# A change to a kernel

A Trainium2 kernel in Tile. Each change is traced through the code before it is run; then its result is given, and at the end why.

## The inputs

From the reference program:

~~~python
D_MODEL = 1024
BATCH = 1
SEQ = 1024
DEPTH = 1
FOX_HEADS = 8
FOX_HEAD_DIM = 128
FOX_WIDTH = FOX_HEADS * FOX_HEAD_DIM
FOX_BLOCK = 128
GDN_HEADS = 8
GDN_HEAD_K = 128
GDN_HEAD_V = 128
GDN_K_WIDTH = GDN_HEADS * GDN_HEAD_K
GDN_V_WIDTH = GDN_HEADS * GDN_HEAD_V
GDN_CONV = 4
GDN_CONV_CH = 2 * GDN_K_WIDTH + GDN_V_WIDTH
GDN_CHUNK = 64
D_FF = 2816
FFN_CONV = 3
EPS = 1e-6
IN_SIZES = (FOX_WIDTH, FOX_WIDTH, FOX_WIDTH, FOX_HEADS,
            GDN_K_WIDTH, GDN_K_WIDTH, GDN_V_WIDTH, GDN_HEADS, GDN_HEADS, GDN_V_WIDTH,
            D_MODEL, D_MODEL)
D_IN = sum(IN_SIZES)
kernel_name = "fox_gdn_parallel_hybrid_convffn"
_drawn_inputs = setup_inputs
def setup_inputs(seed: int = 0) -> dict:
    key = jax.random.key(seed)
    ks = jax.random.split(key, 20)
    L, D = DEPTH, D_MODEL
    nrm = jax.random.normal
    x = nrm(ks[0], (BATCH, SEQ, D), jnp.float32)
    norm_mix = 1.0 + 0.05 * nrm(ks[1], (L, D), jnp.float32)
    w_in = nrm(ks[2], (L, D, D_IN), jnp.float32) * D ** -0.5
    fox_f_bias = 3.0 + 0.5 * nrm(ks[3], (L, FOX_HEADS), jnp.float32)
    gdn_conv_w = nrm(ks[4], (L, GDN_CONV, GDN_CONV_CH), jnp.float32) * GDN_CONV ** -0.5
    gdn_a_log = jnp.log(jax.random.uniform(ks[5], (L, GDN_HEADS), jnp.float32, 1.0, 16.0))
    dt = jnp.exp(jax.random.uniform(ks[6], (L, GDN_HEADS), jnp.float32, math.log(1e-3), math.log(1e-1)))
    gdn_dt_bias = dt + jnp.log(-jnp.expm1(-dt))
    gdn_norm = 1.0 + 0.05 * nrm(ks[7], (L, GDN_HEAD_V), jnp.float32)
    w_branch_fox = nrm(ks[8], (L, FOX_WIDTH, D), jnp.float32) * FOX_WIDTH ** -0.5
    w_branch_gdn = nrm(ks[9], (L, GDN_V_WIDTH, D), jnp.float32) * GDN_V_WIDTH ** -0.5
    w_out = nrm(ks[10], (L, D, D), jnp.float32) * D ** -0.5
    norm_ffn = 1.0 + 0.05 * nrm(ks[11], (L, D), jnp.float32)
    w_up = nrm(ks[12], (L, D, 2 * D_FF), jnp.float32) * D ** -0.5
    ffn_conv_w = nrm(ks[13], (L, FFN_CONV, 2 * D_FF), jnp.float32) * FFN_CONV ** -0.5
    w_down = nrm(ks[14], (L, D_FF, D), jnp.float32) * D_FF ** -0.5
    norm_final = 1.0 + 0.05 * nrm(ks[15], (D,), jnp.float32)
    return {"x": x, "norm_mix": norm_mix, "w_in": w_in, "fox_f_bias": fox_f_bias,
            "gdn_conv_w": gdn_conv_w, "gdn_a_log": gdn_a_log, "gdn_dt_bias": gdn_dt_bias,
            "gdn_norm": gdn_norm, "w_branch_fox": w_branch_fox, "w_branch_gdn": w_branch_gdn,
            "w_out": w_out, "norm_ffn": norm_ffn, "w_up": w_up, "ffn_conv_w": ffn_conv_w,
            "w_down": w_down, "norm_final": norm_final}
def setup_inputs(seed=0):
    import zlib
    import numpy as np
    out = dict(_drawn_inputs(seed))
    spreads = {}
    factors = {'gdn_norm': 3.276}
    for name, (base, spread) in spreads.items():
        noise = np.random.default_rng([zlib.crc32(name.encode()), seed]).standard_normal(out[name].shape)
        drawn = base * np.exp(spread * noise) if base else spread * noise
        out[name] = __import__('jax').numpy.asarray(drawn.astype(out[name].dtype))
    for name, factor in factors.items():
        out[name] = (out[name] * factor).astype(out[name].dtype)
    return out
~~~

## The kernel

This version passes the check below. Parts that the changes do not touch are left out, as marked.

~~~python
from contextlib import ExitStack, nullcontext
import numpy as np
import concourse.bass as bass
import concourse.tile as tile
from concourse import mybir
from concourse.masks import make_identity
F32 = mybir.dt.float32
F32R = mybir.dt.float32r
AF = mybir.ActivationFunctionType
ALU = mybir.AluOpType
AX = mybir.AxisListType
PSUM = bass.MemoryType.PSUM
DRAM = bass.MemoryType.DRAM
P = 128
S = 1024
D = 1024
KD = D // P
NT = S // P
H = 8
NB = S // P
Q = P // 2
# ... lines 22 to 26 left out
NEG = -1e30
NVG = 4
VGW = 262
QSCALE = 128.0 ** -0.5
def take(gen, n):
    for _ in range(n):
# ... lines 33 to 42 left out
    out, live = [None] * len(gens), list(range(len(gens)))
# ... lines 44 to 52 left out
def finish(gen):
    for _ in gen:
        pass
DONE = object()
# ... lines 57 to 61 left out
EARLY = 4
class Block:
# ... lines 64 to 68 left out
    def split(self, hi, lo, src, lo_eng=None):
# ... lines 70 to 73 left out
    def operand(self, src, lo_eng=None):
# ... lines 75 to 89 left out
    def wsplit(self, src, lo_eng=None):
        wr = self.wload(src)
        return [self.operand(wr[:, 512 * i:512 * (i + 1)], lo_eng) for i in range(2)]
    def dense(self, src, ah, al, w=None):
# ... lines 94 to 126 left out
    def strassen(self, jobs, blk, lead=(), pace=1, first=None, later=None, then=None):
# ... lines 128 to 186 left out
        left, right = slice(0, 512), slice(512, 1024)
# ... lines 188 to 200 left out
        else:
            a = bank()
            yield from product(a, next(ops), blk["11"], True)
        p1 = None if summed(0) else copied("x1", a)
        for i, (_, _, done) in enumerate(jobs):
            c1 = chunk("c1")
            if summed(i):
                nc.scalar.copy(c1[:, left], summed(i))
            else:
                b = bank()
                yield from product(b, next(ops), blk["21"], True)
                v.tensor_tensor(c1[:, left], b, p1, ALU.add)
            advance()
            yield from product(a, next(ops), blk["t2"], False)
# ... lines 215 to 217 left out
            p7 = product(d, next(ops), blk["t3"], True)
            for _ in range(6 if i + 1 < len(lead) else 12):
                next(p7)
                yield
            advance()
            yield from product(a, next(ops), blk["t1"], False)
            w = copied("x3", a)
            yield from p7
            c2 = chunk("c2")
            v.tensor_tensor(c2[:, right], d, w, ALU.add)
            advance()
            if i + 1 < n:
                if i + 1 < len(lead):
                    a1 = lead[i + 1][0]
                else:
                    a1 = bank()
                    yield from product(a1, next(ops), blk["11"], True)
                p1 = None if summed(i + 1) else copied("x1", a1)
                advance()
            yield from product(a, next(ops), blk["22"], False)
            nc.scalar.copy(c1[:, right], a)
            rest.append(done(0, c1))
            advance()
            yield from product(d, next(ops), blk["t4"], False)
            v.tensor_tensor(c2[:, left], d, u, ALU.add)
            rest.append(done(1, c2))
# ... lines 244 to 246 left out
        if later is not None:
            later.extend(rest)
        else:
            for r in rest:
                finish(r)
    def blocks(self, pool, names):
        return {n: tuple(pool.tile([P, 4, 512], F32R, name=f"b{n}{x}") for x in "hl") for n in names}
    def block_sums(self, blk, x12, x22, sl, pool, first=None, pin=False):
# ... lines 255 to 261 left out
        t3 = temp()
        ins = v.tensor_tensor(t3, x22, x12, ALU.subtract)
        if pin:
            self.tc.keep_in_program_order(ins)
        put("t3", t3, v if first else g)
        t1 = temp()
        if first:
            v.tensor_tensor(t1, x12, first[0], ALU.subtract)
        else:
            hi, lo = parts("11")
            v.tensor_tensor(t1, x12, hi, ALU.subtract)
            v.tensor_tensor(t1, t1, lo, ALU.subtract)
        t2 = temp()
        v.tensor_tensor(t2, x22, t1, ALU.subtract)
        put("t1", t1, g)
        put("t2", t2, v if first else g)
        t4 = temp()
        if first:
            v.tensor_tensor(t4, first[1], t2, ALU.subtract)
        else:
            hi, lo = parts("21")
            v.tensor_tensor(t4, hi, t2, ALU.subtract)
            v.tensor_tensor(t4, t4, lo, ALU.add)
        put("t4", t4, v if first else g)
    def conv_halves(self, c, w):
        nc, n = self.nc, w.shape[-1]
        ts = []
        for j in range(2):
            t = self.ms.tile([P, 512], F32, tag="cv" if self.ncv else self.ms_tag, bufs=self.ncv or self.nms, name="cv")
            nc.scalar.activation(t, c[:, 512 * j:512 * (j + 1)], AF.Copy, scale=w[:, n - 1:n])
            ts.append(t)
            yield
            for s in range(1, n):
                lo = 0 if j else s
                nc.vector.scalar_tensor_tensor(t[:, lo:], c[:, 512 * j + lo - s:512 * (j + 1) - s], w[:, n - 1 - s:n - s],
                                               t[:, lo:], op0=ALU.mult, op1=ALU.add)
# ... lines 298 to 301 left out
    def rsqrt(self, out, x, mul, add):
# ... lines 303 to 308 left out
        elif n > 1:
            nh = nh.to_broadcast([out.shape[0], n])
        nc.gpsimd.tensor_tensor(out, out, nh, ALU.pow)
    def run(self):
        tc = self.tc
        def pool(stack, name, **kw):
            return stack.enter_context(tc.tile_pool(name=name, bufs=1, reuse_waits="tile", **kw))
        with ExitStack() as ctx:
            self.cp = ctx.enter_context(tc.tile_pool(name="const", bufs=1))
            self.dr = ctx.enter_context(tc.tile_pool(name="scratch", bufs=1, space=DRAM))
            self.constants()
            ctx.enter_context(tc.manual_schedule(engines={mybir.EngineType.PE}))
            psum, left, right = ExitStack(), ExitStack(), ExitStack()
# ... lines 322 to 326 left out
                    self.acc = pool(psum, "ps_acc", space=PSUM)
                self.ms = pool(psum, "ps_ms", space=PSUM)
                self.nms, self.nmm, self.ms_tag, self.ncv = small, mm, "ms", conv
            banks(8)
            blk = self.blocks(pool(right, "hn", side="right"), ("11", "21", "22", "t4"))
            self.st = pool(right, "stream", side="right")
            blk = self.head_in(blk, right)
            banks(2, 4, 2)
            self.wt = pool(right, "weights", side="right")
            self.nw = 4
            self.sx = pool(right, "sums", side="right")
            self.cx = pool(right, "outputs", side="right")
            self.nc_ = 3
# ... lines 340 to 346 stand in the diff
            self.z = []
            def merge_pools():
                left.close()
                self.wt = pool(ctx, "weights2")
                for half, stack in ((1, left), (0, zs)):
# ... lines 352 to 358 stand in the diff
            self.nms, self.ms_tag = 4, "b"
            self.br.append(pool(bs, "br1"))
            def merge_last():
                so.close()
# ... lines 363 to 368 stand in the diff
            blk.update(self.blocks(pool(first, "hn2a", side="right"), ("11", "21")))
            jobs, lead, ready = self.mix_out(blk, zs, lambda: pool(left, "hn2t"))
            self.sx = self.cx = pool(left, "sums2")
            self.nc_ = 3
            rest = []
            def down_inputs():
                first.close()
                return pool(right, "down_in", side="right")
            def down_main():
                left.close()
                return pool(left, "down")
            down = self.ffn_down(down_inputs, down_main, blk["22"])
            self.ffn_up(pool(left, "up"), jobs, blk, lead, ready, rest, down)
            for r in rest:
                finish(r)
            psum.close()
            self.mm = pool(psum, "ps_mm3", space=PSUM)
            finish(down)
            left.close()
            right.close()
            psum.close()
    def constants(self):
# ... lines 391 to 397 left out
        nc.gpsimd.affine_select(out=self.tri, in_=self.tri, compare_op=ALU.is_ge, fill=0.0, base=0,
                                pattern=[[1, P]], channel_multiplier=-1)
# ... lines 400 to 403 left out
    def parameters(self):
        nc, a, cp = self.nc, self.a, self.cp
        def load(name, shape, src):
            t = cp.tile(shape, F32, name=name)
            self.tc.keep_in_program_order(nc.sync.dma_start(t, src))
# ... lines 409 to 414 left out
        self.fb = load("fb", [P, H], a["fox_f_bias"].partition_broadcast(P))
        self.al = load("al", [P, H], a["gdn_a_log"].partition_broadcast(P))
        self.db = load("db", [P, H], a["gdn_dt_bias"].partition_broadcast(P))
# ... lines 418 to 431 left out
    def head_in(self, blk, right):
        tc, nc, a = self.tc, self.nc, self.a
        self.vd = self.dr.tile([S, D], F32, name="vd")
        self.sm = self.cp.tile([P, NT, 24], F32, name="sm")
        with tc.tile_pool(name="hin", bufs=1) as pool, ExitStack() as px:
            xp = px.enter_context(tc.tile_pool(name="xin", bufs=1))
            blk = dict(blk, **self.blocks(pool, ("12",)))
            def part(k, t):
                hi, lo = blk[f"{k // 4 + 1}{t // 4 + 1}"]
                sl = slice(t % 4 * P, (t % 4 + 1) * P)
                return hi[:, k % 4, sl], lo[:, k % 4, sl]
            def wgroup(g, eng):
                wh = pool.tile([P, KD * VGW], F32R, tag="vwh", bufs=2, name="vwh")
                wl = pool.tile([P, KD * VGW], F32R, tag="vwl", bufs=2, name="vwl")
                raw, cuts = [], [slice(q * 2 * VGW, (q + 1) * 2 * VGW) for q in range(4)]
                def high(q, pin):
                    raw.append(pool.tile([P, 2 * VGW], F32, tag="vwr", bufs=4, name="vwr"))
# ... lines 449 to 468 left out
            def rows(g, t, wh, wl):
                ps = self.small()
                o = ps[:, 0:VGW]
                for k in range(KD):
                    w_h, w_l = wh[:, k * VGW:(k + 1) * VGW], wl[:, k * VGW:(k + 1) * VGW]
                    hi, lo = part(k, t)
                    nc.tensor.matmul(o, hi, w_h, start=(k == 0), stop=False)
                    nc.tensor.matmul(o, hi, w_l, start=False, stop=False)
                    nc.tensor.matmul(o, lo, w_h, start=False, stop=(k == KD - 1))
                ev = pool.tile([P, VGW], F32, tag="vev", bufs=4, name="vev")
                nc.scalar.copy(ev, o)
                lo = 0
                if g == 0:
                    nc.vector.tensor_copy(self.sm[:, t, :], ev[:, 0:24])
                    lo = 24
                c0 = g * VGW + lo - 24
                nc.sync.dma_start(self.vd[t * P:(t + 1) * P, c0:c0 + VGW - lo], ev[:, lo:VGW])
            def columns(xn, t):
                tsl = slice(t % 4 * P, (t % 4 + 1) * P)
                for g in range(2):
# ... lines 489 to 495 left out
                    hi, lo = blk[f"{g + 1}{t // 4 + 1}"]
                    self.split(hi[:, :, tsl], lo[:, :, tsl], tmp)
            def whole(n, sl):
                t = pool.tile([P, 4, P], F32, tag="tw", bufs=2, name="tw")
                hi, lo = blk[n]
                nc.gpsimd.tensor_tensor(t, hi[:, :, sl].bitcast(F32), lo[:, :, sl].bitcast(F32), ALU.add)
                return t
            def warm(n):
                ps = self.small()
                for _ in range(n):
# ... lines 506 to 508 left out
            def xload():
                t = len(xs)
                xs.append(xp.tile([P, D], F32, tag="x", bufs=3, name="xt"))
# ... lines 512 to 516 left out
            for t in range(NT):
                xn = self.norm_rows(xs[t], xp, "x")
                if t == 0:
                    group = wgroup(0, nc.vector)
                    w0 = next(group)
                if t + 2 < NT:
                    xload()
                columns(xn, t)
                if t:
                    rows(0, t - 1, *w0)
                else:
                    finish(group)
                    warm(8)
                if t == NT - 2:
                    group = wgroup(1, nc.vector)
                    w1 = next(group)
                    finish(params)
# ... lines 534 to 540 stand in the diff
                    group = wgroup(g, nc.gpsimd)
                    w1 = next(group)
                w = w1
                finish(group)
                take(scalars, 1)
                for t in range(NT):
                    rows(g, t, *w)
                    if (g, t) == (2, 0):
                        self.pin = True
                        self.early = [self.wload(a["w_gdn"][i * H]) for i in range(2)]
                        self.pin = False
                    if t % 4 == 2 and g < 3:
                        sl = slice((2 * (g - 1) + t // 4) * P, (2 * (g - 1) + t // 4 + 1) * P)
                        self.block_sums(blk, whole("12", sl), whole("22", sl), sl, pool, pin=True)
        return {k: v for k, v in blk.items() if k != "12"}
    def scalars(self):
        tc, nc = self.tc, self.nc
        cp = self.cp
        def tl(name, h=H):
            return cp.tile([P, h, NT], F32, name=name)
# ... lines 561 to 563 left out
        def bc(x, h=H):
            return x.unsqueeze(2).to_broadcast([P, h, NT])
# ... lines 566 to 568 left out
        self.rows_d = self.dr.tile([2 * H * NT, P], F32, name="rows")
        with tc.tile_pool(name="scal", bufs=1) as pool:
            def tw(name):
                return pool.tile([P, 2 * H, NT], F32, name=name)
# ... lines 573 to 602 left out
            for t in range(1, NT):
# ... lines 604 to 621 left out
            nc.sync.dma_start(self.rows_d, rT)
        self.dump("gc", self.gc)
        self.dump("rows", self.rows_d)
    def row(self, pool, i, tag, bufs, tiles=slice(0, NT)):
        r = pool.tile([P, (tiles.stop - tiles.start) * P], F32, tag=tag, bufs=bufs, name=tag)
        self.nc.sync.dma_start(
            r, self.rows_d[i * NT + tiles.start:i * NT + tiles.stop, :].rearrange("t c -> (t c)").partition_broadcast(P))
        return r
    def project(self, blk, fox_pool):
        tc, nc, a = self.tc, self.nc, self.a
        dr, cp = self.dr, self.cp
        def spill(name, n=H):
            return [dr.tile([P, S], F32, name=f"{name}{h}") for h in range(n)]
# ... lines 635 to 638 left out
        self.q_d, self.k_d, self.gz_d = (spill(n) for n in ("qd", "kd", "gzd"))
# ... lines 640 to 645 left out
        halves = (slice(0, 512), slice(512, 1024))
        def conv(i, h):
            def gen(_, c):
                ts = yield from self.conv_halves(c, self.cw[:, i * H + h])
                r = pool.tile([P, S], F32, tag="r", bufs=4, name="r")
# ... lines 651 to 655 left out
                if all((j, h) in tiles for j in range(3)):
                    queue.append(products(h))
            return gen
        def spilled(dst):
            def gen(_, c):
# ... lines 661 to 663 left out
        def gate(e):
            def gen(_, c):
                for _ in range(3):
# ... lines 667 to 672 left out
        def gz(h):
            def gen(_, c):
                th = []
                for sl in halves:
                    th.append(self.small())
# ... lines 678 to 683 left out
        def products(h):
# ... lines 685 to 693 left out
                    t = pool.tile([P, 512], F32, tag="sp", bufs=3, name="sp")
# ... lines 695 to 708 left out
            def decay(g):
                t = gr[g].rearrange("p (n c) -> p n c", n=4)
                nc.gpsimd.affine_select(out=t, in_=t, compare_op=ALU.is_ge, fill=NEG, base=0,
                                        pattern=[[0, 4], [1, P]], channel_multiplier=-1)
# ... lines 713 to 729 left out
                    t = pool.tile([P, 512], F32, tag="sp", bufs=3, name="sp")
# ... lines 731 to 762 left out
        tiles, queue = {}, []
# ... lines 764 to 772 left out
        heads, wait, inv, prep, fox, left = 0, 24, None, None, None, len(jobs) * 84
        with ExitStack() as ix:
            for i, _ in enumerate(self.strassen(jobs, blk, pace=3)):
# ... lines 776 to 778 left out
                if heads < H:
                    if not queue:
                        wait = 24
                    elif wait:
                        wait -= 1
                    elif next(queue[0], DONE) is DONE:
# ... lines 785 to 789 left out
                elif inv is None:
# ... lines 791 to 795 left out
                    inv = self.inverse(ix.enter_context(tc.tile_pool(name="inv", bufs=1, reuse_waits="tile")))
                    begin, steps = left, 0
                elif prep is None:
                    if (begin - left) * INVERSE_STEPS >= (begin - 360) * steps:
                        steps += 1
                        if not take(inv, 1):
                            ix.close()
                            finish(sums)
                            prep = self.prepare_lead(ix.enter_context(tc.tile_pool(name="prep", bufs=1, reuse_waits="tile")))
                elif fox is None:
                    if left % 16 == 0 and not take(prep, 1):
                        ix.close()
                        ws.close()
                        fox = self.fox_first(fox_pool())
                        take(fox, 1)
                elif left in (180, 156) or left < 120 and left % 12 == 0:
                    take(fox, 1)
            finish(fox)
# ... lines 814 to 819 left out
    def inverse(self, ip):
# ... lines 821 to 829 left out
        for _ in range(3):
# ... lines 831 to 836 left out
        for s in range(2):
            sl = slice(s * Q, (s + 1) * Q)
            nc.vector.tensor_scalar(br[sl], ps[sl, sl], -1.0, None, op0=ALU.mult)
        for _ in range(4):
            yield
        for r in range(8):
            yield
            sl = slice(8 * r, 8 * r + 8)
# ... lines 845 to 848 left out
        for m in range(Q):
            n = m + 1
            for c0, c1 in inverse_pieces(m):
                r = c1 - c0
                tv = self.ms.tile([P, 512], F32, tag="cv", bufs=self.ncv, name="invt")[:, 0:r * n]
                tv = tv.rearrange("p (c i) -> p c i", c=r)
                tc.keep_in_program_order(
                    nc.vector.tensor_tensor(tv, z[:, m:n, 0:n].to_broadcast([P, r, n]),
                                            z[:, m, c0:c1].unsqueeze(2).to_broadcast([P, r, n]), ALU.mult))
                nc.vector.tensor_tensor(z[:, c0:c1, 0:n], z[:, c0:c1, 0:n], tv, ALU.add)
                yield
            if n % 16 == 0:
                sl = slice(n - 16, n)
                nc.gpsimd.affine_select(out=z[:, sl], in_=z[:, sl], compare_op=ALU.is_ge, fill=0.0, base=n - 16,
                                        pattern=[[1, 16], [-1, Q]], channel_multiplier=0)
                nc.sync.dma_start(self.x_d[sl].rearrange("m n i -> n m i"), z[0:Q, sl])
        for r in range(4):
            sl = slice(16 * r, 16 * r + 16)
# ... lines 867 to 877 left out
    def prepare_merge(self, pool):
# ... lines 879 to 881 left out
        for br in range(2):
            for k in range(4):
                for c in range(0, 512, 256):
# ... lines 885 to 887 left out
                    for half in range(2):
                        self.tc.keep_in_program_order(
                            nc.sync.dma_start(t[:, half], cut(a["w_branch"][KD * br + 4 * half + k])))
# ... lines 891 to 896 left out
    def prepare_lead(self, pool):
        nc, a = self.nc, self.a
        self.lead_d = [self.dr.tile([P, 1024], F32, name=f"lead{i}") for i in range(13)]
        left, right = slice(0, 512), slice(512, 1024)
        def load(src):
            t = pool.tile([P, 1024], F32, tag="raw", bufs=3, name="raw")
            nc.sync.dma_start(t, src)
            return t
        def parts(j, src):
            t = pool.tile([P, 1024], F32R, tag="parts", bufs=4, name="parts")
            self.split(t[:, left], t[:, right], src)
# ... lines 908 to 910 left out
        parts(0, w1[:, left])
        parts(1, w1[:, right])
        yield
        self.weight_sums(w1[:, left], w1[:, right], w2[:, left], w2[:, right])
        for j, t in enumerate((w1[:, left], w2[:, left], w2[:, right], w1[:, right])):
            parts(9 + j, t)
        for j in range(1, 5):
            w = load(a["w_up"][2 * FF_ORDER[j]])
            yield
            parts(2 * j, w[:, left])
            if j < 4:
                parts(2 * j + 1, w[:, right])
    def fox_load(self, dst, src):
# ... lines 924 to 933 stand in the diff
            self.tc.keep_in_program_order(self.nc.scalar.copy(hi[:, sl], raw))
            self.nc.gpsimd.tensor_tensor(lo[:, sl], raw, hi[:, sl].bitcast(F32), ALU.subtract)
    def fox_values(self):
        raw = self.vl.bitcast(F32)
        self.nc.gpsimd.tensor_copy(self.vf, raw[:, 3::4, :])
# ... lines 939 to 998 stand in the diff
        last = 4 * half + 3
        queue = []
        def product():
            j, off, ops = queue.pop(0)
            for i, (v, p) in enumerate(ops):
                nc.tensor.matmul(yps[:, off:], v, p[:, off:] if j < last else p,
                                 start=(j == 0 and i == 0), stop=(j == last))
        for j in range(last + 1):
            t0 = max(j, 4 * half)
            off = (t0 - 4 * half) * P
            tp = self.small()
            for t in range(t0, last + 1):
                o = (t - 4 * half) * P
                nc.tensor.transpose(tp[:, o:o + P], pts[t][:, j * P:(j + 1) * P], self.ident)
            if j < last:
                ph = pool.tile([P, 512], F32R, tag="ph", bufs=4, name="ph")
                pl = pool.tile([P, 512], F32R, tag="pl", bufs=4, name="pl")
                self.split(ph[:, off:], pl[:, off:], tp[:, off:])
                queue.append((j, off, ((vh[:, j, :], ph), (vh[:, j, :], pl), (vl[:, j, :], ph))))
            else:
                pf = pool.tile([P, P], F32, tag="pf", bufs=2, name="pf")
                nc.scalar.copy(pf, tp[:, off:])
                queue.append((j, off, ((vf[:, half, :], pf),)))
            if j >= 3:
                product()
            if j == last:
                product()
            yield
        product()
        yield
        product()
        ye = pool.tile([P, 512], F32, tag="ye", bufs=1, name="ye")
# ... lines 1031 to 1061 stand in the diff
        if True:
            def view(t):
                return t.rearrange("p (n c) -> p n c", n=NB)
            def load(dst, src):
                tc.keep_in_program_order(nc.sync.dma_start(dst, src))
            def prep(h):
                def load_input(dst, src):
                    if h:
                        load(dst, src)
                    else:
                        nc.sync.dma_start(dst, src)
                def ld(tag, src, bufs=3):
                    t = pool.tile([P, NB, P], F32, tag=tag, bufs=bufs, name=tag)
                    load_input(t, view(src))
# ... lines 1076 to 1083 left out
                xt = pool.tile([P, NB, P], F32, tag="sxt", bufs=3, name="sxt")
# ... lines 1085 to 1095 left out
                for t, f in ((vb, self.brk), (kt, self.dkl)):
                    for sl in (slice(0, 4), slice(4, 8)):
# ... lines 1098 to 1112 left out
            def scan(h):
                xt, kt, kT, vb, aq, qd = ready.pop(h)
                o = self.so.tile([P, NB, P], F32, tag="so", bufs=3, name="so")
                sumo = self.so.tile([P, NB], F32, tag="sumo", bufs=3, name="sumo")
                st = None
                for n in range(NB):
                    us = self.acc.tile([P, 512], F32, tag="us", bufs=3, name="us")
                    r = vb[:, n, :]
                    if n:
                        nc.tensor.matmul(us[:, 0:P], kT[:, n, :], st, start=True, stop=True)
# ... lines 1123 to 1131 left out
                    if n:
                        nc.tensor.matmul(op, qd[:, n, :], st, start=True, stop=False)
                    nc.tensor.matmul(op, aq[:, n, :], u, start=(n == 0), stop=True)
                    if n < NB - 1:
                        nc.tensor.matmul(us[:, 2 * P:3 * P], kt[:, n, :], u, start=True, stop=True)
                        s2 = pool.tile([P, P], F32, tag="ss", bufs=6, name="ss")
                        if n:
                            nc.vector.scalar_tensor_tensor(s2, st, self.egl[:, h, n:n + 1], us[:, 2 * P:3 * P],
# ... lines 1140 to 1142 left out
                        st = s2
# ... lines 1144 to 1148 left out
            def columns(h):
                o, sumo = outs.pop(h)
                gz = self.so.tile([P, S], F32, tag="sgz", bufs=1, name="sgz")
# ... lines 1152 to 1159 left out
                for sl in (slice(0, 4), slice(4, 8)):
                    g_.tensor_tensor(o[:, sl], o[:, sl], rs[:, sl].unsqueeze(2).to_broadcast([P, 4, P]), ALU.mult)
                yield
                for g in range(2):
# ... lines 1164 to 1167 left out
                    sl = slice(g * 512, (g + 1) * 512)
# ... lines 1169 to 1176 left out
            def stream(s):
                prev = iter(())
                for h in range(s, H, 2):
                    finish(preps.pop(h))
                    for i, _ in enumerate(scan(h)):
# ... lines 1182 to 1188 left out
                    finish(prev)
                    prev = columns(h)
                for _ in range(0 if s else 3):
                    take(prev, 1)
                    yield
                self.last.append(prev)
            def merge_loads():
                for k, tag in enumerate(("skt", "skT", "svt", "saq")):
                    t = pool.tile([P, NB, P], F32, tag=tag, bufs=3, name=tag)
                    t = t.rearrange("p n c -> p (n c)")
                    for n, sl in (("a11", slice(0, 512)), ("b11", slice(512, 1024))):
                        load(t[:, sl], self.merge_source(0, n, k))
                    self.br_raw.append(t)
            self.last, self.br_raw = [], []
            fox = self.fox(fp, pool)
# ... lines 1204 to 1220 stand in the diff
                i += 1
            before_last()
            for s in streams:
                finish(s)
            take(self.last[1], 1)
    def merge_block(self, pool, br, name, k):
        tag, bufs = (name, 4) if name in ("a11", "b11", "b12", "b21", "b22") else ("wa", 6)
        t = pool.tile([P, 512], F32, tag=tag, bufs=bufs, name=name)
        if name[0] == "s":
            i, j = {"s2": (0, 0), "s3": (0, 1), "s4": (1, 0), "s1": (1, 1)}[name]
            self.nc.sync.dma_start(t, self.ms_d[br][k][i][:, 512 * j:512 * (j + 1)])
            return t
        self.nc.sync.dma_start(t, self.merge_source(br, name, k))
        return t
    def merge_source(self, br, name, k):
# ... lines 1236 to 1238 left out
        src = self.a["w_branch"][KD * br + 4 * row + k] if name[0] == "a" else (self.yf_d, self.yg_d)[br][4 * row + k]
        return src[:, col * 512:(col + 1) * 512]
# ... lines 1241 to 1245 left out
    def merge_first(self, pool):
        self.br, self.br_first = [pool], []
        for k, t in enumerate(self.br_raw):
# ... lines 1249 to 1252 left out
            self.br_first.append((kept, parts))
    def merge(self, last_pool):
# ... lines 1255 to 1257 left out
        def gate(br, half, e, t):
            gt = self.br[2].tile([P, 512], F32, tag="g", bufs=4, name="g")
            nc.sync.dma_start(gt, self.gt_d[KD * br + e][:, half * 512:(half + 1) * 512])
            z = self.z[half][e]
# ... lines 1262 to 1265 left out
        for br in range(2):
# ... lines 1267 to 1273 left out
            def sums2(k):
                b11, b12, b22 = (get(n, k) for n in ("b11", "b12", "b22"))
                v.tensor_tensor(b11, b12, b11, subtract)
                t2 = blocks["t2", k] = temp(1, "t2")
                v.tensor_tensor(t2, b22, b11, subtract)
                g.tensor_tensor(b12, b22, b12, subtract)
            def sums7(k):
                v.tensor_tensor(get("b21", k), get("b21", k), blocks["t2", k], subtract)
# ... lines 1282 to 1304 left out
            plan = (("a11", "b11", "a", None, after1), ("a12", "b21", "b", sums2, after2),
                    ("s2", "t2", "a", None, after6), ("s3", "b12", "b", sums7, after7),
# ... lines 1307 to 1309 left out
            for n, (wn, yn, tag, sums, after) in enumerate(plan):
                fresh = n in (0, 1, 3)
                if fresh:
                    banks[tag] = [self.mm.tile([P, 512], F32, tag=tag, bufs=4, name=tag) for _ in range(4)]
                ps, last = banks[tag], []
                for k in range(4):
                    if br == n == 0:
                        blocks["b11", k], (w, y) = self.br_first[k]
                    elif br == 0 and n == 1:
# ... lines 1319 to 1327 left out
                    else:
                        last.append((k, 4, y, w, fresh))
                for i in range(4):
                    for args in last:
                        self.half_product(ps[i], i, *args)
                    after(i, ps[i])
                if br == n == 0:
                    finish(self.last[1])
                    last_pool()
    def tile_product(self, o, i, k, nk, w, yh, yl, js=range(2)):
        sl = slice(i * P, (i + 1) * P)
        for lhs, part, first, last in ((yh, 0, True, False), (yh, 1, False, False), (yl, 0, False, True)):
            for j in js:
                self.nc.tensor.matmul(o[j], lhs[:, sl], w[j][part],
                                      start=(first and k == 0), stop=(last and k == nk - 1))
    def half_product(self, o, i, k, nk, w, y, first):
        sl = slice(i * P, (i + 1) * P)
        (w_h, w_l), (y_h, y_l) = w, y
        for n, (lhs, rhs) in enumerate(((y_h, w_h), (y_h, w_l), (y_l, w_h))):
            self.nc.tensor.matmul(o, lhs[:, sl], rhs, start=(first and k == 0 and n == 0),
                                  stop=(k == nk - 1 and n == 2), skip_group_check=True)
    def rows_product(self, ps, *operands):
        for i, o in enumerate(ps):
            self.tile_product(o, i, *operands)
            yield
    def mix_out(self, blk, z0, t_pool):
        tc, nc, a = self.tc, self.nc, self.a
        self.h_d = [self.dr.tile([P, D], F32, name=f"hd{t}") for t in range(NT)]
        halves = (slice(0, 512), slice(512, 1024))
        with tc.tile_pool(name="mo", bufs=1, side="right", reuse_waits="tile") as pool:
# ... lines 1358 to 1392 left out
            def rows(t, ps, ht):
# ... lines 1394 to 1400 left out
                def steps():
# ... lines 1402 to 1405 left out
                    else:
                        x12, x22 = transposed(xn, 0, t), transposed(xn, 1, t)
                        yield
                        first = [kept[t - 4, g] for g in range(2)] if t >= 6 else None
# ... lines 1410 to 1429 left out
            first = self.strassen_lead(5, blk, z[0:2], (z[4], z[5], z[6], z[2]), lead)
# ... lines 1431 to 1438 left out
    def ffn_up(self, pool, jobs, blk, lead, first, later, then):
# ... lines 1440 to 1449 left out
        def put_parts(n, k, t):
            hi = pool.tile([P, 512], F32R, tag="hy", bufs=3, name="hy")
# ... lines 1452 to 1489 left out
    def ffn_down(self, input_pool, main_pool, spare):
        nc, a = self.nc, self.a
        v, g = nc.vector, nc.gpsimd
        left, right = slice(0, 512), slice(512, 1024)
        inputs = input_pool()
        pool = nfin = ss = None
        held = []
# ... lines 1497 to 1528 left out
            t = pool.tile([P, 512], F32, tag="t2", bufs=2, name="t2")
# ... lines 1530 to 1546 left out
        def add(t, sl, x, eng=v):
# ... lines 1548 to 1557 left out
        def output(t, ot, side=slice(0, D)):
# ... lines 1559 to 1603 left out
        def operands(n, k):
            name, _, weights, _ = plan[n]
# ... lines 1606 to 1615 left out
        def product(n):
            _, tag, _, after = plan[n]
# ... lines 1618 to 1622 left out
            ps, last = banks[tag], []
# ... lines 1624 to 1703 left out
~~~

## The check

Each version is built for the chip and then run in the instruction-level simulator with its race detector on. The run must end, and the outputs must be finite and agree with the reference within bounds. A version can fail by a data race, a semaphore race, a deadlock, NaN or inf, wrong values, a read of memory that it has not written, or a refusal by the build. The simulator fills memory that was never written with NaN and refuses most reads of bytes that still belong to an earlier tile. Tile gives a tile its slot at its first write; tiles of one tag take their slots in the order in which the code first writes them, while other ready work may be reordered; a deadlock over slots is found when the kernel is built. The race detector takes semaphore waits and drains, with what follows from them, as order. Queue order serves between TensorE's matmuls and transposes, except in the row-tile case below; on another engine it does not order a compute instruction's write after an earlier compute instruction's read, whatever the distance. It also counts as data races, when nothing orders them, two engines on one PSUM bank and 32-partition quadrant, reads included; two matmuls from different row tiles of one tiling mode into one bank and quadrant; and two Pool instructions in which different Q7 cores both read or both write the same 16 partitions, the cores being counted from each operand's start partition. A wait on an engine's compute instruction covers its earlier compute instructions. Most reads of SBUF or PSUM bytes last written under another tensor's name are refused, padding included.

## Change 1, to the kernel above

~~~diff
--- before.py
+++ after.py
@@ -340,7 +340,6 @@
             self.project(blk, lambda: pool(left, "fox_in"))
             right.close()
             banks(4)
-            self.st = pool(ctx, "stream2", side="right")
             so, sc = ExitStack(), ExitStack()
             self.so = pool(so, "so", side="right")
             zs, bs = ExitStack(), ExitStack()
@@ -352,7 +351,7 @@
                     zp = pool(stack, f"z{half}")
                     self.z.insert(0, [zp.tile([P, 512], F32, name=f"z{half}{e}") for e in range(KD)])
                 self.merge_first(pool(bs, "br0"))
-            self.mix([pool(left, f"fox{i}") for i in range(4)], pool(sc, "scan", side="right"), merge_pools)
+            self.mix([pool(left, f"fox{i}") for i in range(5)], pool(sc, "scan", side="right"), merge_pools)
             sc.close()
             psum.close()
             self.mm = self.ms = pool(psum, "ps_merge", space=PSUM)
@@ -363,6 +362,7 @@
                 self.br.append(pool(bs, "br2"))
             self.merge(merge_last)
             bs.close()
+            self.st = pool(ctx, "stream2", side="right")
             banks(2, 6)
             first = ExitStack()
             blk = self.blocks(pool(right, "hn2", side="right"), ("22",))
@@ -534,7 +534,7 @@
             rows(0, NT - 1, *w0)
             px.close()
             blk.update(self.blocks(right.enter_context(tc.tile_pool(name="hnt", bufs=1, side="right", reuse_waits="tile")),
-                                   ("t2", "t3", "t1")))
+                                   ("t1", "t2", "t3")))
             scalars = self.scalars()
             for g in range(1, NVG):
                 if g > 1:
@@ -924,10 +924,10 @@
         self.nc.sync.dma_start(dst.bitcast(F32), src)
     def fox_load_values(self, h):
         self.fox_load(self.vl, self.vd[:, h * P:(h + 1) * P].rearrange("(t p) d -> p t d", p=P))
-    def fox_query(self):
-        self.fox_parts(self.qh, self.ql)
-    def fox_key(self):
-        self.fox_parts(self.kh, self.kl)
+    def fox_query(self, h):
+        self.fox_parts(*self.sets[h % 2][0:2])
+    def fox_key(self, h):
+        self.fox_parts(*self.sets[h % 2][2:4])
     def fox_parts(self, hi, lo):
         for sl in (slice(0, 512), slice(512, 1024)):
             raw = lo[:, sl].bitcast(F32)
@@ -939,60 +939,72 @@
         for sl in (slice(0, 4), slice(4, 8)):
             self.tc.keep_in_program_order(self.nc.scalar.copy(self.vh[:, sl], raw[:, sl]))
             self.nc.gpsimd.tensor_tensor(self.vl[:, sl], raw[:, sl], self.vh[:, sl].bitcast(F32), ALU.subtract)
-    def fox_bias(self, h):
-        nc = self.nc
-        nc.sync.dma_start(self.cr, self.rows_d[(H + h) * NT:(H + h + 1) * NT, :].rearrange("t c -> (t c)")
-                          .partition_broadcast(P))
-        nc.gpsimd.affine_select(out=self.cd.rearrange("p (n c) -> p n c", n=NT),
-                                in_=self.cr.rearrange("p (n c) -> p n c", n=NT),
-                                compare_op=ALU.is_ge, fill=NEG, base=0, pattern=[[0, NT], [-1, P]],
+    def fox_bias(self, h, half):
+        nc, n = self.nc, NT // 2
+        cr, cd = self.bias(h, half)
+        r0 = (H + h) * NT + half * n
+        nc.sync.dma_start(cr, self.rows_d[r0:r0 + n, :].rearrange("t c -> (t c)").partition_broadcast(P))
+        nc.gpsimd.affine_select(out=cd.rearrange("p (n c) -> p n c", n=n), in_=cr.rearrange("p (n c) -> p n c", n=n),
+                                compare_op=ALU.is_ge, fill=NEG, base=0, pattern=[[0, n], [-1, P]],
                                 channel_multiplier=1)
+    def bias(self, h, half):
+        return (self.crh if half else self.sets[h % 2][4]), self.cd[half]
+    def fox_set(self, pool):
+        return ([pool.tile([P, S], F32R, name=n) for n in ("qh", "ql", "kh", "kl")]
+                + [pool.tile([P, 512], F32, name="crl")])
+    def fox_load_head(self, h):
+        _, ql, _, kl, _ = self.sets[h % 2]
+        self.fox_load(ql, self.q_d[h])
+        self.fox_load(kl, self.k_d[h])
+        self.fox_bias(h, 0)
     def fox_first(self, pool):
         self.fox_in = pool
-        self.qh, self.ql, self.kh, self.kl = (pool.tile([P, S], F32R, name=n) for n in ("qh", "ql", "kh", "kl"))
-        self.cr, self.cd = (pool.tile([P, S], F32, name=n) for n in ("cr", "cd"))
+        self.sets = [self.fox_set(pool)]
+        self.crh = pool.tile([P, 512], F32, name="crh")
+        self.cd = [pool.tile([P, 512], F32, name=f"cd{i}") for i in range(2)]
         self.vl = pool.tile([P, NT, P], F32R, name="vl")
-        self.fox_load(self.ql, self.q_d[0])
-        self.fox_load(self.kl, self.k_d[0])
-        self.fox_bias(0)
+        self.fox_load_head(0)
         self.fox_load_values(0)
+        self.fox_bias(0, 1)
         yield
-        self.fox_query()
+        self.fox_query(0)
         yield
-        self.fox_key()
+        self.fox_key(0)
         yield
         self.pts = []
         for t in range(EARLY):
             yield from self.probs(0, t, self.pts)
     def probs(self, h, t, pts):
-        nc, pool, qh, ql, kh, kl = self.nc, self.fox_in, self.qh, self.ql, self.kh, self.kl
+        nc, pool, (qh, ql, kh, kl, _) = self.nc, self.fox_in, self.sets[h % 2]
         n = (t + 1) * P
         tsl = slice(t * P, n)
-        w = n if t < 4 else n // 2
-        p = (pool if t < EARLY else self.probs_pool if t < 4 else self.probs_late).tile([P, n], F32, tag=f"p{t}", name=f"p{t}")
+        p = (pool if t < EARLY else self.probs_late).tile([P, n], F32, tag=f"p{t}", name=f"p{t}")
         mx = pool.tile([P, 4], F32, tag="mx", bufs=4, name="mx")
-        top = NEG
-        for lo in range(0, n, w):
+        top, i = NEG, 0
+        for half, lo in enumerate(range(0, n, 512)):
             sp = self.small()
-            sl = slice(lo, lo + max(w, 2 * P))
+            hi = min(lo + 512, n)
+            sl = slice(lo, max(hi, lo + 2 * P))
             o = sp[:, 0:sl.stop - lo]
             nc.tensor.matmul(o, qh[:, tsl], kh[:, sl], start=True, stop=False)
             nc.tensor.matmul(o, qh[:, tsl], kl[:, sl], start=False, stop=False)
             nc.tensor.matmul(o, ql[:, tsl], kh[:, sl], start=False, stop=True)
-            for c0, c1, src in ((lo, min(lo + w, t * P), self.cr), (max(lo, t * P), lo + w, self.cd)):
+            cr, cd = self.bias(h, half)
+            for c0, c1, src in ((lo, min(hi, t * P), cr), (max(lo, t * P), hi, cd)):
                 if c0 >= c1:
                     continue
-                i = (c0 > lo) + 2 * (lo > 0)
-                nc.vector.tensor_tensor_reduce(p[:, c0:c1], sp[:, c0 - lo:c1 - lo], src[:, c0:c1], 1.0, top,
+                nc.vector.tensor_tensor_reduce(p[:, c0:c1], sp[:, c0 - lo:c1 - lo], src[:, c0 - lo:c1 - lo], 1.0, top,
                                                ALU.add, ALU.max, mx[:, i:i + 1])
-                top = mx[:, i:i + 1]
-            yield
+                top, i = mx[:, i:i + 1], i + 1
+            if hi < n:
+                yield
         mm = pool.tile([P, 2], F32, tag="mm", bufs=4, name="mm")
         nc.vector.tensor_scalar(mm[:, 0:1], top, -QSCALE, None, op0=ALU.mult)
         nc.scalar.activation(p, p, AF.Exp, bias=mm[:, 0:1], scale=QSCALE, accum_out=mm[:, 1:2])
         nc.vector.reciprocal(mm[:, 1:2], mm[:, 1:2])
         nc.vector.tensor_scalar(p, p, mm[:, 1:2], None, op0=ALU.mult)
         pts.append(p)
+        yield
     def attend(self, h, half, pts):
         nc, pool, vh, vl, vf = self.nc, self.attend_pool, self.vh, self.vl, self.vf
         yps = self.acc.tile([P, 512], F32, tag="ya", bufs=1, name="ya")
@@ -1031,31 +1043,43 @@
         nc.scalar.copy(ye, yps)
         nc.sync.dma_start(self.yf_d[h][:, half * 512:(half + 1) * 512], ye)
     def fox(self, pools, scan_pool):
-        self.attend_pool, self.probs_late, values, self.probs_pool = pools
+        self.attend_pool, self.probs_late, values, other, _ = pools
         self.vh = values.tile([P, NT, P], F32R, name="vh")
         self.vf = scan_pool.tile([P, 2, P], F32, name="vf")
-        self.fox_values()
+        self.sets.append(self.fox_set(other))
+        pts = self.pts
         for h in range(H):
-            pts = [] if h else self.pts
-            for t in range(len(pts), NT):
-                yield from self.probs(h, t, pts)
-                if h and t == 4:
+            more, after = h + 1 < H, []
+            first, last = self.attend(h, 0, pts), self.attend(h, 1, pts)
+            def late():
+                for t in range(4, NT):
+                    yield from self.probs(h, t, pts)
+            def early():
+                for t in range(4 if more else 0):
+                    yield from self.probs(h + 1, t, after)
+            late, early = late(), early()
+            order = [first, late, late] * 4 + [first, early, early, early, last, last, last, early] + [last] * 6
+            for i, part in enumerate(order):
+                if i == 0:
+                    if h == 0:
+                        self.fox_values()
+                    if more:
+                        self.fox_load_head(h + 1)
+                elif i == 4 and h:
                     self.fox_values()
-            for half in range(2):
-                for i, _ in enumerate(self.attend(h, half, pts)):
-                    if h + 1 < H and half == 0:
-                        if i == 0:
-                            self.fox_load(self.ql, self.q_d[h + 1])
-                            self.fox_load(self.kl, self.k_d[h + 1])
-                            self.fox_bias(h + 1)
-                    elif h + 1 < H:
-                        if i == 1:
-                            self.fox_query()
-                        elif i == 4:
-                            self.fox_key()
+                elif more and i == 6:
+                    self.fox_query(h + 1)
+                elif more and i == 8:
+                    self.fox_key(h + 1)
+                if next(part, DONE) is not DONE:
                     yield
-            if h + 1 < H:
+                if more and i == 12:
+                    self.fox_bias(h + 1, 1)
+            for part in (first, late, early, last):
+                finish(part)
+            if more:
                 self.fox_load_values(h + 1)
+            pts = after
     def mix(self, fp, pool, before_last):
         tc, nc, a = self.tc, self.nc, self.a
         self.yf_d, self.yg_d = ([self.dr.tile([P, S], F32, name=f"{n}{h}") for h in range(H)] for n in ("yfd", "ygd"))
@@ -1204,17 +1228,17 @@
             streams = [stream(0), stream(1)]
             i = 0
             while take(fox, 1):
-                if i in (0, 9):
+                if i in (0, 6):
                     preps[i > 0] = prep(int(i > 0))
-                if i in (0, 8, 11):
+                if i in (0, 5, 8):
                     take(preps[0], 1)
-                elif i in (9, 16, 19):
+                elif i in (6, 14, 17):
                     take(preps[1], 1)
-                if i >= 21:
+                if i >= 19:
                     if i % 2:
                         for s in streams:
                             take(s, 1)
-                elif i >= 12 and i % 2:
+                elif i >= 9 and i % 2:
                     take(streams[0], 1)
                 if i == 180:
                     merge_loads()
~~~

### Trace

1. Hunks, in order.
- The right-side `stream2` pool moves from before `so` to after `bs.close()`.
- `mix` gets five `fox{i}` pools instead of four.
- The block names become `("t1", "t2", "t3")`, an allocation order only.
- `fox_query` and `fox_key` take a head and index `self.sets[h % 2]`.
- `fox_bias` works on halves. `cr` and `cd` of `[P, S]` become `crl` (one per set), one `crh`, and `cd[0]` and `cd[1]`, each `[P, 512]`.
- `probs` cuts at 512 columns, uses bias halves, and yields once per piece, the last time after `pts.append(p)`.
- `fox` interleaves `attend(h, 0)`, `attend(h, 1)`, late probs of `h` and early probs of `h+1` through `order`.
- The trip numbers in `mix` that start `preps` and `streams` change.

2. Pools. `fox_in` before held four `[P, S]` tiles, `cr`, `cd` and `vl`: 28 KiB per partition, besides `p` and the small tiles. Now one set is 16 + 2 KiB, `crh` 2, two `cd` 4 and `vl` 4: 28 KiB again. `other` holds the second set, 18 KiB, in a pool whose earlier use was `probs_pool`; with `EARLY = 4` the branch `t < 4` after `t < EARLY` was never taken. The moved `stream2` pool returns some room. Neighbouring pool sizes are left out, so the full total cannot be formed.

3. `self.st` between its two openings. The printed mix and merge lines allocate from `pool`, `self.so`, `self.acc`, `self.mm` and `self.br`, among others, not from `self.st`. It is reopened before `mix_out`. The omitted lines cannot be checked; nothing printed fails here.

4. Pieces of `probs`.
- `t=0`: `n=128`, `hi=128`, `sl = 0:256`, diagonal from `cd[0][:, 0:128]`. One yield.
- `t=3`: `n=512`, `cr` 0:384, `cd[0]` 384:512, `i` reaches 2. One yield.
- `t=4`: the first piece is 0:512, all from `crl`, since `max(0, 512) >= 512`; then a yield. The second has `lo=512`, `hi=640`, `sl=512:768`; its `cr` range is empty and its `cd` range is `cd[1][:, 0:128]`. Then the final yield.
- `t=7`: `crl` 0:512, `crh` 0:384, `cd[1]` 384:512. `i` uses 0, 1, 2, within `mx`'s four columns.

Late thus yields eight times and early four. The bias rows `(H+h)*NT + half*4` match the tile index, so the indices close.

5. Does an early bias load spoil a late probability? `fox_load_head(h+1)` at `i=0` writes `crl` of the other set and `cd[0]`. Late tiles `t>=4` read `crl` of set `h % 2`, and only `cd[1]`. `fox_bias(h+1, 1)` follows trip `i=12`; late's eighth call is at `i=11`. Tile tracks these write-after-read edges. Closed.

6. Positions in `order`. `[first, late, late] * 4` fills 0 to 11. Then 12 is `first`, 13 to 15 `early`, 16 to 18 `last`, 19 `early`, and 20 to 25 `last`. So `first` is resumed at 0, 3, 6, 9, 12: five times. Late is resumed eight times, matching its eight yields. Early is resumed four times, matching four. `last` is resumed nine times.

7. Are the early `p` slots free? `p0` to `p3` of head `h+1` are written at `i=13` onwards. The transposes of `pts[0]` to `pts[3]` are in `attend(h, 0)`, at `i=0, 3, 6, 9`. `attend(h, 1)` starts with `t0 = max(j, 4)` and reads only `pts[4..7]`. All readers of the old `p0..p3` stand before the new writers. Closed.

8. Values. `fox_values()` at `i=4` for `h > 0` writes `vh` and `vf`; the first product of that head comes at `i=9`. The previous head's products are all written before, since `finish` ends each head. `fox_load_values(h+1)` comes after those. Closed.

9. How many yields does `attend(h, 0)` have? `last = 3`. The loop yields for `j=0, 1, 2, 3`: four. After it come `product()`, `yield`, `product()`, then `ye` and `nc.scalar.copy(ye, yps)`. That makes five yields. At `j=3` the two `product()` calls pop entries 0 and 1; the call at `i=12` pops entry 2 and stops at the fifth yield. Entry 3, `vf` with `pf`, and the copy out of `yps` need a sixth resumption. `order` holds no sixth `first`.

10. Where does the sixth happen? Only in `for part in (first, late, early, last): finish(part)`, after all 26 trips.

11. What does `last` emit meanwhile? `attend(h, 1)` has `last = 7`. Its resumptions at 16, 17, 18 do `j=0, 1, 2`, with transposes and splits only. At `i=20`, `j=3` satisfies `if j >= 3: product()`, a matmul with `start=True` into its own `yps`. Resumptions 20 to 25 emit products 0 to 6 of half 1.

12. Does the second `yps` have a slot of its own? `yps = self.acc.tile([P, 512], F32, tag="ya", bufs=1, name="ya")`. There is one slot. The first `ya` tile takes it at `i=9`. It is released only after all its accessors, including the last `product()` and `nc.scalar.copy(ye, yps)` emitted by `finish(first)`. The second `ya` tile first writes at `i=20`, so that matmul must wait for the release.

13. Can the scheduler move the first tile's last matmul ahead? `tc.manual_schedule(engines={mybir.EngineType.PE})` holds TensorE to the order written, and `fox` runs in it. In that order the half-1 product of `i=20` stands before entry 3 of half 0. The earlier matmul waits for the release, the release waits for the ScalarE copy, and the copy waits for the later matmul. TensorE cannot pass its own waiting matmul: the Trainium skill's TensorE page says MATMULs stay in program order, only LDWEIGHTS being pulled ahead. The cycle is closed, already at `h=0`.

14. Does another bank relieve it? The tag has `bufs=1` and no other `ya` slot is printed. The old loop ran `for half in range(2)` to exhaustion, so the half-0 copy always preceded the half-1 products; the new order loses that.

15. The remaining `mix` trip numbers only move `prep` and `streams` resumptions. Lines of `prep` and `scan` are left out; this cannot undo step 13.

16. Weighing: the `ya` cycle is certain on every schedule and shows while slots are allocated at build. A space refusal cannot be computed from the printed lines and has no direct evidence. The forecast is a deadlock: half 1's first product waits for the single `ya` slot, which half 0 frees only through a matmul placed later on TensorE.

Verdict before the run: it deadlocks (chance of passing: 4 in 100).

### Result

The version deadlocked.

~~~text
DeadlockException: Deadlock detected!
Tile sxt_9207 (needed by I-9208, InstMemset from kernel.py::1109) is waiting for a slot of tag 'sxt' (without tag= or offset=, a tile's tag is its name) of pool 'scan' (bufs=3); all of that tag's slots are held by sxt_8410, sxt_8499, sxt_9006.
Tile sgz_9585 (needed by I-9586, InstDMACopy from kernel.py::1176) is waiting for a slot of tag 'sgz' (without tag= or offset=, a tile's tag is its name) of pool 'so' (bufs=1); all of that tag's slots are held by sgz_9396.
Tile ya_8653 (needed by I-8731, InstMatmult from kernel.py::1016) is waiting for a slot of tag 'ya' (without tag= or offset=, a tile's tag is its name) of pool 'ps_acc' (bufs=1); all of that tag's slots are held by ya_8394.
If the tiles on a line above must be live at the same time, raise bufs= for their tag or give some of them another tag.
  line 1724, in kernel: with tile.TileContext(nc, schedule_with_timeline_sim=True) as tc:
~~~

## Trying a fix

Steps 9 to 13 found this: `ya_8653` is half 1's `yps`, I-8731 its first product, `ya_8394` half 0's unfinished tile. The `sxt` and `sgz` waits likely follow from stalled TensorE work. `order` needs a sixth `first` before the fourth `last`.

~~~diff
--- before.py
+++ after.py
@@ -1059,5 +1059,5 @@
                     yield from self.probs(h + 1, t, after)
             late, early = late(), early()
-            order = [first, late, late] * 4 + [first, early, early, early, last, last, last, early] + [last] * 6
+            order = [first, late, late] * 4 + [first, early, first, early, early, last, last, last, early] + [last] * 6
             for i, part in enumerate(order):
                 if i == 0:
~~~

The sixth `first` emits half 0's last product and the `ye` copy at i=14, ahead of half 1's first product, now at i=21. It returns `DONE`, so no yield is added and the trip numbers in `mix` keep their meaning; every hook stands at i=12 or before. No space is added. The risk is a fault in left-out `prep` or `scan` lines behind the `sxt` and `sgz` waits, or a race that the deadlock hid. Chance of passing: 84 in 100.

The patched version passed the check.

The run confirms that the sixth `first` lets the version pass the check; the patched version was not run on a chip. The patch cures the fault and keeps the interleaving, with `yps` of half 0 now copied out at i=14. It gives up only the deferral of that last product and copy to `finish`. A second `ya` slot would also break the cycle, if PSUM has room. That the `sxt` and `sgz` waits followed rested on left-out lines, and was marked likely.

## Why change 1 failed

With `bufs=1`, no instruction that the release of the earlier tile needs may stand behind the next tile's first write on an engine held to written order. The rule comes from `tag="ya", bufs=1` and from `manual_schedule`, which keeps TensorE in written order. Before the change, the loop `for half in range(2)` ran half 0 to its end, its copy out of `yps` included, before half 1 began. The new `order` left half 0's last matmul to `finish`, behind half 1's first product.

On a chip. The build stops while the instructions are being ordered, so no program exists and nothing reaches a chip.

The trace in hindsight. The forecast was right, and by the reported cause. Steps 9 to 13 decided it and hold. The message names two more waits, `sxt` and `sgz`, which the trace did not foresee; both went once `order` was mended. Steps 2, 3 and 15 rested partly on left-out lines. The patched version leaves the pools, the bias halves, the early `p` slots and the trip numbers in place and passed, which settles those doubts for the simulator.

To carry over. When a change interleaves generators that share a tag with fewer slots than they hold tiles at once, under a manual TensorE order, count each generator's resumptions, including the one after its final yield. Check that every instruction on that engine that the earlier tile's release needs, here the matmul that the final copy waits for, is emitted before the first write of the tile that takes its slot. The copy itself, on an engine that Tile may reorder, need not be written first.
